# A change to a kernel

A Trainium2 kernel in Tile. Each change is traced through the code before it is run; then its result is given, and at the end why.

## The reference

~~~python
import numpy as np
def setup_inputs():
    N, E, D = 512, 65536, 1024
    return {
        "features": np.random.randn(N, D).astype(np.float32),
        "src": np.random.randint(0, N, size=(E,)).astype(np.int64),
        "dst": np.random.randint(0, N, size=(E,)).astype(np.int64),
        "w": np.random.randn(D, D).astype(np.float32),
    }
def reference(features, src, dst, w):
    N, D = features.shape
    src_feat = features[src]
    msg = src_feat @ w
    out = np.zeros((N, D), dtype=np.float32)
    np.add.at(out, dst, msg)
    return out.astype(np.float32)
import numpy as _np_drawn
_drawn = setup_inputs
def setup_inputs():
    _np_drawn.random.seed(125018694)
    return _drawn()
~~~

## The kernel

This version passes the check below.

~~~python
from contextlib import ExitStack
import concourse.bass as bass
import concourse.tile as tile
from concourse import bass_utils, mybir
from concourse._compat import with_exitstack
from concourse.masks import make_identity
F32 = mybir.dt.float32
F16 = mybir.dt.float16
BF16 = mybir.dt.bfloat16
F8 = mybir.dt.float8e5
F8E4 = mybir.dt.float8e4
I32 = mybir.dt.int32
I16 = mybir.dt.int16
U8 = mybir.dt.uint8
Alu = mybir.AluOpType
Act = mybir.ActivationFunctionType
DR = mybir.MatmulPerfMode.DoubleRow
P = 128
N = 512
D = 1024
E = 65536
NT = E // P
NS = N // P
ND = D // P
LANES = 4
KR = 32
KU = 25
HALVES = 2
HR = P // HALVES
BK = 4
BT = HALVES * BK
NB = NT // BT
WD, WS = 64, 32
NW = WS + WD
FAR = -(2.0 ** 39)
BITS = (2, 3, 4, 7, 8, 0)
CHUNKS = (32, 64, 96, 160, 160)
def count_in_full(ctx, tc, sb, ring, psum, raw, f_sb, w_sb, out):
    nc = tc.nc
    ident = sb.tile([P, P], F16, name="ident")
    make_identity(nc, ident[:])
    ft_sb = sb.tile([P, ND, NS, P], F16, name="ft_sb")
    h_sb = sb.tile([P, NS, D], F16, name="h_sb")
    for i in range(NS):
        ps = psum.tile([P, ND, P], F16, name="ft_ps", tag="bank")
        for m in range(ND):
            nc.tensor.transpose(ps[:, m, :], f_sb[:, i, m * P : (m + 1) * P], ident[:])
        nc.vector.tensor_copy(ft_sb[:, :, i, :], ps[:])
        for h in range(2):
            ps = psum.tile([P, 512], F32, name="h_ps", tag="bank")
            for m in range(ND):
                nc.tensor.matmul(
                    ps[:], ft_sb[:, m, i, :], w_sb[:, m, h * 512 : (h + 1) * 512], start=(m == 0), stop=(m == ND - 1)
                )
            nc.vector.tensor_copy(h_sb[:, i, h * 512 : (h + 1) * 512], ps[:])
    keys = sb.tile([P, 2, NT], I16, name="keys")
    low = sb.tile([P, NT], I16, name="low")
    bits = sb.tile([P, NT], I16, name="bits")
    nc.vector.tensor_copy(keys[:, 1, :], raw[:, 0, :, 0])
    nc.vector.tensor_copy(low[:], raw[:, 1, :, 0])
    nc.vector.tensor_scalar(keys[:, 0, :], low[:], 3, 7, op0=Alu.bitwise_and, op1=Alu.logical_shift_left)
    for m, right in ((384, 2), (28, 0), (96, 5)):
        nc.vector.tensor_scalar(bits[:], low[:], m, right, op0=Alu.bitwise_and, op1=Alu.logical_shift_right)
        nc.vector.tensor_tensor(keys[:, 0, :], keys[:, 0, :], bits[:], op=Alu.add)
    W = 4
    wide = sb.tile([P, N], I16, name="wide")
    nc.gpsimd.iota(wide[:], pattern=[[1, N]], base=0, channel_multiplier=0)
    zero = sb.tile([P, N], BF16, name="zero")
    nc.vector.memset(zero[:], 0.0)
    full = [psum.tile([P, N], F32, name=f"full{i}", tag="bank") for i in range(NS)]
    for i in range(NS):
        nc.tensor.matmul(full[i][:], zero[:, 0:P], zero[:], start=True, stop=False, skip_group_check=True)
    key = sb.tile([P, 2, W], I16, name="key")
    hot = sb.tile([P, 2, W, N], BF16, name="hot")
    with tc.For_i(0, NT, W) as t:
        nc.vector.tensor_copy(key[:, 0, :], keys[:, 0, bass.ds(t, W)])
        nc.vector.tensor_copy(key[:, 1, :], keys[:, 1, bass.ds(t, W)])
        for a in range(2):
            nc.vector.tensor_tensor(
                hot[:, a],
                wide[:].unsqueeze(1).broadcast_to([P, W, N]),
                key[:, a].unsqueeze(2).broadcast_to([P, W, N]),
                op=Alu.is_equal,
            )
        for u in range(W):
            for i in range(NS):
                nc.tensor.matmul(
                    full[i][:], hot[:, 0, u, i * P : (i + 1) * P], hot[:, 1, u, :],
                    start=False, stop=False, skip_group_check=True,
                )
    whole = sb.tile([P, N], I32, name="whole")
    part = sb.tile([P, N], I32, name="part")
    c16 = sb.tile([P, 2, NS, N], F16, name="c16")
    for i in range(NS):
        nc.tensor.matmul(full[i][:], zero[:, 0:P], zero[:], start=False, stop=True, skip_group_check=True)
        nc.vector.tensor_copy(whole[:], full[i][:])
        nc.vector.tensor_scalar(part[:], whole[:], 255, None, op0=Alu.bitwise_and)
        nc.vector.tensor_copy(c16[:, 0, i, :], part[:])
        nc.vector.tensor_scalar(part[:], whole[:], 8, None, op0=Alu.logical_shift_right)
        nc.vector.tensor_copy(c16[:, 1, i, :], part[:])
    for b in range(NS):
        o_sb = ring.tile([P, D], F32, name="o_full", tag="o_full", bufs=1)
        for h in range(2):
            ps = [psum.tile([P, 512], F32, name=f"part_ps{a}", tag="bank") for a in range(2)]
            for a in range(2):
                for i in range(NS):
                    nc.tensor.matmul(
                        ps[a][:], c16[:, a, i, b * P : (b + 1) * P], h_sb[:, i, h * 512 : (h + 1) * 512],
                        start=(i == 0), stop=(i == NS - 1),
                    )
            o = o_sb[:, h * 512 : (h + 1) * 512]
            nc.vector.tensor_copy(o, ps[0][:])
            nc.vector.scalar_tensor_tensor(o, ps[1][:], 256.0, o, op0=Alu.mult, op1=Alu.add)
        nc.sync.dma_start(out[b * P : (b + 1) * P, :], o_sb[:])
@with_exitstack
def kernel_body(
    ctx: ExitStack,
    tc: tile.TileContext,
    features: bass.AP,
    src: bass.AP,
    dst: bass.AP,
    w: bass.AP,
    out: bass.AP,
):
    nc = tc.nc
    sb = ctx.enter_context(tc.tile_pool(name="sb", bufs=1))
    ring = ctx.enter_context(tc.tile_pool(name="ring", bufs=4))
    acc = ctx.enter_context(tc.tile_pool(name="acc", bufs=1, space=bass.MemoryType.PSUM))
    psum = ctx.enter_context(tc.tile_pool(name="psum", bufs=6, space=bass.MemoryType.PSUM))
    order = ExitStack()
    order.enter_context(tc.manual_schedule())
    v = nc.vector
    raw = sb.tile([P, 2, NT, 4], I16, name="raw")
    src_v = src.rearrange("(p j) -> p j", p=P)
    dst_v = dst.rearrange("(p j) -> p j", p=P)
    for lo, hi in ((0, 32), (32, 128), (128, NT)):
        nc.sync.dma_start(raw[:, 0, lo:hi], dst_v[:, lo:hi].bitcast(I16))
        (nc.scalar if lo == 0 else nc.sync).dma_start(raw[:, 1, lo:hi], src_v[:, lo:hi].bitcast(I16))
    f_sb = sb.tile([P, NS, D], F16, name="f_sb")
    w_sb = sb.tile([P, ND, D], F16, name="w_sb")
    def load_f():
        for u in range(4):
            nc.gpsimd.dma_start(
                f_sb[32 * u : 32 * u + 32],
                features[128 * u : 128 * u + 128].rearrange("(k y i) d -> y k i d", k=4, i=NS),
            )
    def load_w(h):
        nc.gpsimd.dma_start(
            w_sb[:, 4 * h : 4 * h + 4, :],
            w[512 * h : 512 * h + 512, :].rearrange("(m p) d -> p m d", p=P),
        )
    row = sb.tile([P, 1], I16, name="row")
    nc.gpsimd.iota(row[:], pattern=[[0, 1]], base=0, channel_multiplier=1)
    shift = sb.tile([P, 5], I16, name="shift")
    nc.gpsimd.iota(shift[:], pattern=[[1, 5]], base=0, channel_multiplier=0)
    codes = sb.tile([P, 3, KR], BF16, name="codes")
    nc.gpsimd.memset(codes[:], 0.0)
    nc.gpsimd.memset(codes[:, 0, 10:11], FAR)
    nc.gpsimd.memset(codes[:, 1, 11:12], FAR)
    nc.gpsimd.memset(codes[:, 0:2, 22:23], 27.0 * 2.0**14)
    nc.gpsimd.memset(codes[:, 2, 23:24], -12.0 * 2.0**14)
    nc.gpsimd.memset(codes[:, 2, 24:25], 24.0 * 2.0**14)
    even = sb.tile([P, 2], F32, name="even")
    nc.gpsimd.memset(even[:], 0.0)
    for l in range(LANES):
        nc.gpsimd.memset(even[KR * l : KR * l + KR, l % 2 : l % 2 + 1], 1.0)
    ones = sb.tile([P, 1], F32, name="ones")
    nc.gpsimd.memset(ones[:], 1.0)
    feats = [sb.tile([P, max(CHUNKS) // BK, KR], I32, name=f"feat{a}") for a in range(2)]
    blank = sb.tile([P, P], BF16, name="blank")
    v.memset(blank[:], 0.0)
    for a in range(2):
        nc.scalar.copy(
            feats[a][:, :, KU:KR], blank[:].bitcast(I32)[:, 0:1].unsqueeze(2).broadcast_to([P, max(CHUNKS) // BK, KR - KU])
        )
    junk = psum.tile([P, 512], F32, name="junk", tag="bank")
    def warm(n):
        for _ in range(n):
            nc.tensor.matmul(
                junk[:], blank[0:HR, :], blank[0:HR, :].unsqueeze(1).broadcast_to([HR, 4, P]), start=True, stop=True
            )
    wbit = sb.tile([P, 5], I16, name="wbit")
    code_t = sb.tile([P, NW], BF16, name="code_t")
    code_2 = sb.tile([P, 2, NW], BF16, name="code_2")
    v.tensor_tensor(wbit[:], row[:].broadcast_to([P, 5]), shift[:], op=Alu.logical_shift_right)
    v.tensor_scalar(wbit[:], wbit[:], 1, None, op0=Alu.bitwise_and)
    for c in range(2):
        for o, x in (
            (codes[:, 0:2, c : c + 9 : 2], wbit[:].unsqueeze(1).broadcast_to([P, 2, 5])),
            (codes[:, 2, 12 + c : 12 + c + 9 : 2], wbit[:]),
        ):
            v.tensor_scalar(o, x, float(c), FAR, op0=Alu.is_equal, op1=Alu.mult)
    v.transpose(code_t[:], codes[:].rearrange("p g r -> p (g r)"))
    for a in range(2):
        v.tensor_scalar(code_2[:, a, :], code_t[:], even[:, a : a + 1], None, op0=Alu.mult)
    warm(8)
    todo = []
    ready = [0]
    credit = [0.0]
    def do():
        op, ns, z = todo.pop(0)
        op()
        credit[0] -= ns
        ready[0] = z or ready[0]
    def spend(ns):
        credit[0] += ns
        while todo and credit[0] >= todo[0][1]:
            do()
    def need(z):
        while ready[0] < z:
            do()
            credit[0] = max(credit[0], 0.0)
    def then(op, n, rate, z=None):
        todo.append((op, 70 + n * rate, z))
    raw8 = raw[:].rearrange("p a t x -> p a (t x)").bitcast(U8).rearrange("p a (t x) -> p a t x", x=8)
    pack = [sb.tile([P, 2, 2, max(CHUNKS) // BK, 2], I32, name=f"pack{a}") for a in range(2)]
    side = [sb.tile([P, max(CHUNKS) // BK, 2], I16, name=f"side{a}") for a in range(2)]
    rows = sb.tile([P, NT // BK, KR], I32, name="rows")
    rows8 = rows[:].rearrange("p g e -> p (g e)").bitcast(F8).rearrange("p (g e) -> p g e", e=P)
    def prep(a, lo, n):
        G = n // BK
        g0 = lo // BK
        feat = feats[a % 2][:, 0:G]
        f16 = feats[a % 2][:].rearrange("p g r -> p (g r)").bitcast(I16).rearrange("p (g r) -> p g r", r=2 * KR)[:, 0:G]
        x = pack[a % 2]
        x16 = x[:].rearrange("p h a g c -> p (h a g c)").bitcast(I16).rearrange(
            "p (h a g c) -> p h a g c", h=2, a=2, c=4)[:, :, :, 0:G]
        x8 = x[:].rearrange("p h a g c -> p (h a g c)").bitcast(U8).rearrange(
            "p (h a g c) -> p h a g c", h=2, a=2, c=8)[:, :, :, 0:G]
        w16 = side[a % 2][:, 0:G]
        def narrow(h):
            then(lambda: v.tensor_copy(
                x8[:, h, :, :, 0:4], raw8[:, :, lo : lo + n, h].rearrange("p a (g t) -> p a g t", t=BK)
            ), 2 * n, 0.52)
        def bit(q):
            left = 5 - BITS[q] % 8
            op = Alu.logical_shift_left if left >= 0 else Alu.logical_shift_right
            i = x16[:, BITS[q] // 8, 0:2 if q < 5 else 1]
            o = f16[:, :, 4 * q : 4 * q + 48].rearrange("p g (a z) -> p a g z", a=2)[:, :, :, 0:4] if q < 5 else f16[:, :, 20:24].unsqueeze(1)
            then(lambda: v.tensor_scalar(o, i, abs(left), 0x2020, op0=op, op1=Alu.bitwise_and), 2 * n if q < 5 else n, 0.26)
        def value(o, i, m, k):
            then(lambda: v.tensor_scalar(o, i, m, k, op0=Alu.bitwise_and, op1=Alu.bitwise_xor), n // 2, 0.26)
        dst, sr = x16[:, 0, 0, :, 0:2], x16[:, 0, 1, :, 0:2]
        narrow(0)
        narrow(1)
        value(f16[:, :, 44:46], dst, 0x6060, 0x0C0C)
        value(w16, dst, 0x0202, 0x0C0C)
        for h in range(2):
            then(lambda h=h: v.tensor_scalar(x16[:, h, :, :, 2:4], x16[:, h, :, :, 0:2], -1, None, op0=Alu.bitwise_xor), n, 0.26)
        value(f16[:, :, 46:48], sr, 0x6363, 0x0F0F)
        bit(0)
        bit(1)
        then(lambda: v.scalar_tensor_tensor(f16[:, :, 48:50], sr, 0x6060, w16, op0=Alu.bitwise_and, op1=Alu.bitwise_or), n // 2, 1.04)
        for q in range(2, 6):
            bit(q)
        step = 4 if a == 0 else 8
        for h in range(0, G, step):
            e = min(h + step, G)
            then(lambda h=h, e=e: v.transpose(
                rows[:, g0 + h : g0 + e].rearrange("p g r -> p (g r)"), feat[:, h:e].rearrange("p g r -> p (g r)")
            ), 32 * (e - h), 1.04, g0 + e)
    hot = [None] * NB
    def score(b):
        ps = [psum.tile([P, BK, NW], F32, name="score", tag="bank", padded_shape=[P, BK, 128]) for _ in range(HALVES)]
        for k in range(0, BK, 2):
            for a in range(HALVES):
                r = slice(HR * a, HR * a + HR)
                nc.tensor.matmul(
                    ps[a][:, k : k + 2, :], rows8[r, (b * BK + k) // 2, :], code_2[r], start=True, stop=True
                )
        return ps
    def clip(b, ps):
        hot[b] = []
        for a in range(HALVES):
            h = ring.tile([P, BK, NW], I32, name="hot", tag="hot", bufs=16)
            if (b % 5 in (0, 2) and a == 1):
                v.tensor_scalar(h[:], ps[a][:], 0.0, None, op0=Alu.max)
            else:
                nc.scalar.activation(h[:], ps[a][:], Act.Relu)
            hot[b].append(h)
        spend(400)
    cnt = [acc.tile([P, 256], F32, name=f"cnt{a}", tag=f"cnt{a}", padded_shape=[P, 512]) for a in range(HALVES)]
    begun = [False]
    def pair(o8, last):
        for a in range(HALVES):
            r = slice(HR * a, HR * a + HR)
            nc.tensor.matmul(
                cnt[a][:], o8[r, :, 4 * WD : 4 * NW], o8[r, :, 0 : 4 * WD], start=not begun[0], stop=last, perf_mode=DR
            )
        begun[0] = True
    def count(b):
        for t in range(HALVES):
            o8 = hot[b][t][:].rearrange("p k w -> p (k w)").bitcast(F8).rearrange("p (k c) -> p k c", k=BK)
            for k in range(0, BK, 2):
                pair(o8[:, k : k + 2], b == NB - 1 and t == HALVES - 1 and k == BK - 2)
    for a, n in enumerate(CHUNKS):
        prep(a, sum(CHUNKS[:a]), n)
    def before(b):
        return [c for c in range(NB) if min(c + (2 if c < 4 else 3), NB) == b]
    for b in range(NB + 1):
        for c in before(b):
            count(c)
        if b == NB:
            break
        need((b + 1) * BT // LANES)
        clip(b, score(b))
        warm((1 if b < 4 else 0))
        if b == 28:
            go = sb.tile([1, 1], I32, name="go")
            nc.gpsimd.tensor_copy(go[:], rows[0:1, ready[0] - 1, 0:1])
            load_f()
            load_w(0)
            load_w(1)
    v_i = sb.tile([P, 256], I32, name="v_i")
    dig_i = sb.tile([P, 2, NS, 256], I32, name="dig_i")
    sums = sb.tile([P, 3], F32, name="sums")
    spare = sb.tile([P, NS * 256], BF16, name="spare")
    def digit(j, i, c=slice(0, 256)):
        k = 3 * i + 12 * j
        if k == 21:
            v.tensor_scalar(dig_i[:, j, i, c], v_i[:, c], k, None, op0=Alu.logical_shift_right)
        else:
            v.tensor_scalar(dig_i[:, j, i, c], v_i[:, c], k, 7, op0=Alu.logical_shift_right, op1=Alu.bitwise_and)
    part = [sb.tile([P, P], F32, name=f"part{h}") for h in range(2)]
    half = (slice(0, P), slice(P, 256))
    for h, c in enumerate(half):
        nc.scalar.copy(part[h][:], cnt[0][:, c])
    for h, c in enumerate(half):
        v.tensor_tensor(v_i[:, c], part[h][:], cnt[1][:, c], op=Alu.add)
        digit(0, 0, c)
    digit(0, 1)
    whole = sb.tile([P, 256], F32, name="whole_f")
    for h, c in enumerate(half):
        v.tensor_tensor(whole[:, c], part[h][:], cnt[1][:, c], op=Alu.add)
    for i in range(2, NS):
        digit(0, i)
    for i in range(NS):
        digit(1, i)
    v.tensor_reduce(sums[:, 2:3], whole[:], axis=mybir.AxisListType.X, op=Alu.max)
    v.tensor_scalar(sums[:, 2:3], sums[:, 2:3], 2.0**24, 2.0**20, op0=Alu.is_ge, op1=Alu.mult)
    at_ps = [psum.tile([P, 512], F32, name=f"at{m}", tag="bank") for m in range(ND - 2)]
    at_ps += [acc.tile([P, 512], F32, name=f"at_last{a}", tag=f"cnt{a}") for a in range(2)]
    at_sb = sb.tile([P, ND, 2, 256], F16, name="at_sb")
    for j in range(2):
        c = slice(256 * j, 256 * j + 256)
        for i in range(NS):
            parts = [(m, 0, 256) for m in range(ND)]
            if i == j == 0:
                parts = [(m, lo, lo + P) for lo in (0, P) for m in range(ND - 2)] + parts[-2:]
            for m, lo, hi in parts:
                nc.tensor.matmul(
                    at_ps[m][:, 256 * j + lo : 256 * j + hi], f_sb[:, i, m * P : (m + 1) * P],
                    dig_i[:, j, i, lo:hi].bitcast(F8E4)[:, 0::4],
                    start=(i == j == lo == 0), stop=(i == NS - 1), skip_group_check=True,
                )
        for m in range(ND):
            if m % 2:
                v.tensor_scalar(at_sb[:, m, j, :].rearrange("p (u k y) -> p u k y", y=8, k=4), at_ps[m][:, c].rearrange("p (u y k) -> p u k y", y=8, k=4), 2.0**9, None, op0=Alu.mult)
            else:
                nc.scalar.activation(at_sb[:, m, j, :].rearrange("p (u k y) -> p u k y", y=8, k=4), at_ps[m][:, c].rearrange("p (u y k) -> p u k y", y=8, k=4), Act.Copy, scale=2.0**9)
        nc.scalar.activation(
            spare[:], dig_i[:, j].rearrange("p i c -> p (i c)"), Act.Copy, accum_out=sums[:, j : j + 1]
        )
    out_v = out.rearrange("(p j b) d -> j b p d", j=2, b=2)
    flag = sb.tile([1, 1], I32, name="flag")
    rs = sb.tile([P, 1], F32, name="rs")
    for n, (j, b) in enumerate(((0, 0), (0, 1), (1, 0), (1, 1))):
        for lo, hi in ((0, 512), (512, 1024)) if n < 3 else ((0, 512), (512, 768), (768, 896), (896, 1024)):
            ps = psum.tile([P, hi - lo], F32, name="o_ps", tag="bank", padded_shape=[P, 512])
            for m in range(ND):
                nc.tensor.matmul(
                    ps[:], at_sb[:, m, j, b * P : (b + 1) * P], w_sb[:, m, lo:hi], start=(m == 0), stop=(m == ND - 1)
                )
            o_sb = ring.tile([P, hi - lo], F32, name="o_sb", tag="o_sb", bufs=6, padded_shape=[P, 512])
            on_act = lo in (0, 768)
            (nc.scalar.copy if on_act else v.tensor_copy)(o_sb[:], ps[:])
            (nc.scalar if lo == 768 else nc.sync).dma_start(out_v[j, b, :, lo:hi], o_sb[:])
        if n == 0:
            v.tensor_reduce(rs[:], sums[:], axis=mybir.AxisListType.X, op=Alu.add)
        if n == 1:
            tot_ps = psum.tile([1, 1], F32, name="tot_ps", tag="bank", padded_shape=[P, 512])
            nc.tensor.matmul(tot_ps[:], rs[:], ones[:], start=True, stop=True)
            v.tensor_scalar(flag[:], tot_ps[:], float(E), None, op0=Alu.not_equal)
    order.close()
    over = nc.values_load(flag[0:1, 0:1], min_val=0, max_val=1)
    with tc.If(over > 0):
        count_in_full(ctx, tc, sb, ring, psum, raw, f_sb, w_sb, out)
_INS = ['features', 'src', 'dst', 'w']
_OUTS = [((512, 1024), 'float32')]
def kernel(**inputs):
    import numpy as _np
    import concourse.bacc as _bacc
    import concourse.tile as _tile
    from concourse import mybir as _mybir
    from concourse.bass_utils import run_bass_kernel_spmd as _run
    nc = _bacc.Bacc("TRN2", target_bir_lowering=False, num_devices=1)
    arrays, args = {}, []
    for name in _INS:
        a = _np.ascontiguousarray(inputs[name])
        if a.dtype.kind in "iu":
            a = a.astype(_np.int64)
        arrays[f"in_{name}_dram"] = a
        args.append(nc.dram_tensor(f"in_{name}_dram", a.shape, _mybir.dt.from_np(a.dtype), kind="ExternalInput").ap())
    for i, (shape, dtype) in enumerate(_OUTS):
        dt = _mybir.dt.from_np(_np.dtype(dtype))
        args.append(nc.dram_tensor(f"out_{i}_dram", shape, dt, kind="ExternalOutput").ap())
    with _tile.TileContext(nc) as tc:
        kernel_body(tc, *args)
    r = _run(nc, [arrays], core_ids=[0])
    got = tuple(r.results[0][f"out_{i}_dram"] for i in range(len(_OUTS)))
    return got[0]
~~~

## The check

Each version is built for the chip and then run in the instruction-level simulator with its race detector on. The run must end, and the outputs must be finite and agree with the reference within bounds. A version can fail by a data race, a semaphore race, a deadlock, NaN or inf, wrong values, a read of memory that it has not written, or a refusal by the build. The simulator fills memory that was never written with NaN and refuses most reads of bytes that still belong to an earlier tile. Tile gives a tile its slot at its first write; tiles of one tag take their slots in the order in which the code first writes them, while other ready work may be reordered; a deadlock over slots is found when the kernel is built.

## Change 1, to the kernel above

~~~diff
--- before.py
+++ after.py
@@ -25,16 +25,16 @@
 LANES = 4
 KR = 32
 KU = 25
-HALVES = 2
-HR = P // HALVES
 BK = 4
-BT = HALVES * BK
-NB = NT // BT
+SIZES = (2, 3, 3) + (5,) * 24
+NB = len(SIZES)
+MOST = 5
+FIRST = [sum(SIZES[:b]) for b in range(NB + 1)]
 WD, WS = 64, 32
 NW = WS + WD
 FAR = -(2.0 ** 39)
 BITS = (2, 3, 4, 7, 8, 0)
-CHUNKS = (32, 64, 96, 160, 160)
+CHUNKS = (32, 60, 100, 160, 160)
 def count_in_full(ctx, tc, sb, ring, psum, raw, f_sb, w_sb, out):
     nc = tc.nc
     ident = sb.tile([P, P], F16, name="ident")
@@ -125,8 +125,9 @@
     nc = tc.nc
     sb = ctx.enter_context(tc.tile_pool(name="sb", bufs=1))
     ring = ctx.enter_context(tc.tile_pool(name="ring", bufs=4))
-    acc = ctx.enter_context(tc.tile_pool(name="acc", bufs=1, space=bass.MemoryType.PSUM))
-    psum = ctx.enter_context(tc.tile_pool(name="psum", bufs=6, space=bass.MemoryType.PSUM))
+    banks = ExitStack()
+    acc = banks.enter_context(tc.tile_pool(name="acc", bufs=1, space=bass.MemoryType.PSUM))
+    psum = banks.enter_context(tc.tile_pool(name="psum", bufs=1, space=bass.MemoryType.PSUM))
     order = ExitStack()
     order.enter_context(tc.manual_schedule())
     v = nc.vector
@@ -160,10 +161,6 @@
     nc.gpsimd.memset(codes[:, 0:2, 22:23], 27.0 * 2.0**14)
     nc.gpsimd.memset(codes[:, 2, 23:24], -12.0 * 2.0**14)
     nc.gpsimd.memset(codes[:, 2, 24:25], 24.0 * 2.0**14)
-    even = sb.tile([P, 2], F32, name="even")
-    nc.gpsimd.memset(even[:], 0.0)
-    for l in range(LANES):
-        nc.gpsimd.memset(even[KR * l : KR * l + KR, l % 2 : l % 2 + 1], 1.0)
     ones = sb.tile([P, 1], F32, name="ones")
     nc.gpsimd.memset(ones[:], 1.0)
     feats = [sb.tile([P, max(CHUNKS) // BK, KR], I32, name=f"feat{a}") for a in range(2)]
@@ -173,15 +170,14 @@
         nc.scalar.copy(
             feats[a][:, :, KU:KR], blank[:].bitcast(I32)[:, 0:1].unsqueeze(2).broadcast_to([P, max(CHUNKS) // BK, KR - KU])
         )
-    junk = psum.tile([P, 512], F32, name="junk", tag="bank")
+    junk = psum.tile([P, 512], F32, name="junk", tag="bank0")
     def warm(n):
         for _ in range(n):
             nc.tensor.matmul(
-                junk[:], blank[0:HR, :], blank[0:HR, :].unsqueeze(1).broadcast_to([HR, 4, P]), start=True, stop=True
+                junk[:], blank[0:KR, :], blank[0:KR, :].unsqueeze(1).broadcast_to([KR, 4, P]), start=True, stop=True
             )
     wbit = sb.tile([P, 5], I16, name="wbit")
     code_t = sb.tile([P, NW], BF16, name="code_t")
-    code_2 = sb.tile([P, 2, NW], BF16, name="code_2")
     v.tensor_tensor(wbit[:], row[:].broadcast_to([P, 5]), shift[:], op=Alu.logical_shift_right)
     v.tensor_scalar(wbit[:], wbit[:], 1, None, op0=Alu.bitwise_and)
     for c in range(2):
@@ -191,8 +187,6 @@
         ):
             v.tensor_scalar(o, x, float(c), FAR, op0=Alu.is_equal, op1=Alu.mult)
     v.transpose(code_t[:], codes[:].rearrange("p g r -> p (g r)"))
-    for a in range(2):
-        v.tensor_scalar(code_2[:, a, :], code_t[:], even[:, a : a + 1], None, op0=Alu.mult)
     warm(8)
     todo = []
     ready = [0]
@@ -260,52 +254,55 @@
                 rows[:, g0 + h : g0 + e].rearrange("p g r -> p (g r)"), feat[:, h:e].rearrange("p g r -> p (g r)")
             ), 32 * (e - h), 1.04, g0 + e)
     hot = [None] * NB
-    def score(b):
-        ps = [psum.tile([P, BK, NW], F32, name="score", tag="bank", padded_shape=[P, BK, 128]) for _ in range(HALVES)]
-        for k in range(0, BK, 2):
-            for a in range(HALVES):
-                r = slice(HR * a, HR * a + HR)
-                nc.tensor.matmul(
-                    ps[a][:, k : k + 2, :], rows8[r, (b * BK + k) // 2, :], code_2[r], start=True, stop=True
-                )
+    def lane(l):
+        return slice(KR * l, KR * l + KR)
+    def score(b, l):
+        n = SIZES[b]
+        ps = psum.tile([P, n, NW], F32, name=f"score{l}", tag=f"bank{l}", padded_shape=[P, n, 512 // n])
+        for k in range(n):
+            nc.tensor.matmul(ps[:, k, :], rows8[lane(l), FIRST[b] + k, :], code_t[lane(l)], start=True, stop=True)
         return ps
-    def clip(b, ps):
-        hot[b] = []
-        for a in range(HALVES):
-            h = ring.tile([P, BK, NW], I32, name="hot", tag="hot", bufs=16)
-            if (b % 5 in (0, 2) and a == 1):
-                v.tensor_scalar(h[:], ps[a][:], 0.0, None, op0=Alu.max)
-            else:
-                nc.scalar.activation(h[:], ps[a][:], Act.Relu)
-            hot[b].append(h)
+    def clip(b, l, ps):
+        if l == 0:
+            hot[b] = ring.tile([P, LANES, SIZES[b], NW], I32, name="hot", tag="hot", padded_shape=[P, LANES, MOST, NW], bufs=4)
+        h = hot[b][:, l]
+        if (b > 3 and (l == 3 or (l == 1 and b % 3 == 0))):
+            v.tensor_scalar(h, ps[:], 0.0, None, op0=Alu.max)
+        else:
+            nc.scalar.activation(h, ps[:], Act.Relu)
         spend(400)
-    cnt = [acc.tile([P, 256], F32, name=f"cnt{a}", tag=f"cnt{a}", padded_shape=[P, 512]) for a in range(HALVES)]
-    begun = [False]
-    def pair(o8, last):
-        for a in range(HALVES):
-            r = slice(HR * a, HR * a + HR)
-            nc.tensor.matmul(
-                cnt[a][:], o8[r, :, 4 * WD : 4 * NW], o8[r, :, 0 : 4 * WD], start=not begun[0], stop=last, perf_mode=DR
-            )
-        begun[0] = True
-    def count(b):
-        for t in range(HALVES):
-            o8 = hot[b][t][:].rearrange("p k w -> p (k w)").bitcast(F8).rearrange("p (k c) -> p k c", k=BK)
-            for k in range(0, BK, 2):
-                pair(o8[:, k : k + 2], b == NB - 1 and t == HALVES - 1 and k == BK - 2)
+    cnt = [acc.tile([P, 256], F32, name=f"cnt{l}", tag=f"cnt{l}", padded_shape=[P, 512]) for l in range(LANES)]
+    seen = [0] * LANES
+    def count(q, l):
+        b, h, k = q
+        o8 = hot[b][:].rearrange("p l k w -> p l (k w)").bitcast(F8).rearrange("p l (k c) -> p l k c", k=SIZES[b])
+        o8 = o8[lane(l), 2 * h : 2 * h + 2, k]
+        nc.tensor.matmul(
+            cnt[l][:], o8[:, :, 4 * WD : 4 * NW], o8[:, :, 0 : 4 * WD],
+            start=seen[l] == 0, stop=seen[l] == NT // 2 - 1, perf_mode=DR,
+        )
+        seen[l] += 1
     for a, n in enumerate(CHUNKS):
         prep(a, sum(CHUNKS[:a]), n)
-    def before(b):
-        return [c for c in range(NB) if min(c + (2 if c < 4 else 3), NB) == b]
-    for b in range(NB + 1):
-        for c in before(b):
-            count(c)
-        if b == NB:
-            break
-        need((b + 1) * BT // LANES)
-        clip(b, score(b))
+    def pairs(b):
+        return [(b, h, k) for h in range(2) for k in range(SIZES[b])]
+    for b in range(NB + 2):
+        todo_c = pairs(b - 2) if b >= 2 else []
+        if b < NB:
+            need(FIRST[b + 1])
+        at = [0] * LANES
+        steps = len(todo_c)
+        for l in range(LANES):
+            if b < NB:
+                clip(b, l, score(b, l))
+            upto = steps * (l + 1) // LANES
+            for x in range(LANES):
+                y = min(steps, upto + (1 if x <= l else -1)) if l < LANES - 1 else steps
+                while at[x] < y:
+                    count(todo_c[at[x]], x)
+                    at[x] += 1
         warm((1 if b < 4 else 0))
-        if b == 28:
+        if b == 10:
             go = sb.tile([1, 1], I32, name="go")
             nc.gpsimd.tensor_copy(go[:], rows[0:1, ready[0] - 1, 0:1])
             load_f()
@@ -321,32 +318,35 @@
             v.tensor_scalar(dig_i[:, j, i, c], v_i[:, c], k, None, op0=Alu.logical_shift_right)
         else:
             v.tensor_scalar(dig_i[:, j, i, c], v_i[:, c], k, 7, op0=Alu.logical_shift_right, op1=Alu.bitwise_and)
-    part = [sb.tile([P, P], F32, name=f"part{h}") for h in range(2)]
+    part = [[sb.tile([P, P], F32, name=f"part{l}{h}") for h in range(2)] for l in range(LANES)]
+    whole = sb.tile([P, 256], F32, name="whole_f")
     half = (slice(0, P), slice(P, 256))
     for h, c in enumerate(half):
-        nc.scalar.copy(part[h][:], cnt[0][:, c])
+        for l in (0, 2):
+            nc.scalar.copy(part[l][h][:], cnt[l][:, c])
     for h, c in enumerate(half):
-        v.tensor_tensor(v_i[:, c], part[h][:], cnt[1][:, c], op=Alu.add)
+        for l in (1, 3):
+            v.tensor_tensor(part[l][h][:], part[l - 1][h][:], cnt[l][:, c], op=Alu.add)
+        v.tensor_tensor(v_i[:, c], part[1][h][:], part[3][h][:], op=Alu.add)
         digit(0, 0, c)
     digit(0, 1)
-    whole = sb.tile([P, 256], F32, name="whole_f")
     for h, c in enumerate(half):
-        v.tensor_tensor(whole[:, c], part[h][:], cnt[1][:, c], op=Alu.add)
+        nc.gpsimd.tensor_tensor(whole[:, c], part[1][h][:], part[3][h][:], op=Alu.add)
     for i in range(2, NS):
         digit(0, i)
     for i in range(NS):
         digit(1, i)
     v.tensor_reduce(sums[:, 2:3], whole[:], axis=mybir.AxisListType.X, op=Alu.max)
     v.tensor_scalar(sums[:, 2:3], sums[:, 2:3], 2.0**24, 2.0**20, op0=Alu.is_ge, op1=Alu.mult)
-    at_ps = [psum.tile([P, 512], F32, name=f"at{m}", tag="bank") for m in range(ND - 2)]
-    at_ps += [acc.tile([P, 512], F32, name=f"at_last{a}", tag=f"cnt{a}") for a in range(2)]
+    at_ps = [psum.tile([P, 512], F32, name=f"at{m}", tag=f"bank{m}") for m in range(4)]
+    at_ps += [acc.tile([P, 512], F32, name=f"at_last{l}", tag=f"cnt{l}") for l in range(4)]
     at_sb = sb.tile([P, ND, 2, 256], F16, name="at_sb")
     for j in range(2):
         c = slice(256 * j, 256 * j + 256)
         for i in range(NS):
             parts = [(m, 0, 256) for m in range(ND)]
             if i == j == 0:
-                parts = [(m, lo, lo + P) for lo in (0, P) for m in range(ND - 2)] + parts[-2:]
+                parts = [(m, lo, lo + P) for lo in (0, P) for m in range(4)] + parts[-4:]
             for m, lo, hi in parts:
                 nc.tensor.matmul(
                     at_ps[m][:, 256 * j + lo : 256 * j + hi], f_sb[:, i, m * P : (m + 1) * P],
@@ -364,9 +364,13 @@
     out_v = out.rearrange("(p j b) d -> j b p d", j=2, b=2)
     flag = sb.tile([1, 1], I32, name="flag")
     rs = sb.tile([P, 1], F32, name="rs")
+    turn = 0
     for n, (j, b) in enumerate(((0, 0), (0, 1), (1, 0), (1, 1))):
         for lo, hi in ((0, 512), (512, 1024)) if n < 3 else ((0, 512), (512, 768), (768, 896), (896, 1024)):
-            ps = psum.tile([P, hi - lo], F32, name="o_ps", tag="bank", padded_shape=[P, 512])
+            ps = (psum if turn < 4 else acc).tile(
+                [P, hi - lo], F32, name="o_ps", tag=f"bank{turn}" if turn < 4 else f"cnt{turn - 4}", padded_shape=[P, 512]
+            )
+            turn = (turn + 1) % 8
             for m in range(ND):
                 nc.tensor.matmul(
                     ps[:], at_sb[:, m, j, b * P : (b + 1) * P], w_sb[:, m, lo:hi], start=(m == 0), stop=(m == ND - 1)
@@ -378,10 +382,12 @@
         if n == 0:
             v.tensor_reduce(rs[:], sums[:], axis=mybir.AxisListType.X, op=Alu.add)
         if n == 1:
-            tot_ps = psum.tile([1, 1], F32, name="tot_ps", tag="bank", padded_shape=[P, 512])
+            tot_ps = acc.tile([1, 1], F32, name="tot_ps", tag="cnt3", padded_shape=[P, 512])
             nc.tensor.matmul(tot_ps[:], rs[:], ones[:], start=True, stop=True)
             v.tensor_scalar(flag[:], tot_ps[:], float(E), None, op0=Alu.not_equal)
     order.close()
+    banks.close()
+    psum = ctx.enter_context(tc.tile_pool(name="psum_full", bufs=6, space=bass.MemoryType.PSUM))
     over = nc.values_load(flag[0:1, 0:1], min_val=0, max_val=1)
     with tc.If(over > 0):
         count_in_full(ctx, tc, sb, ring, psum, raw, f_sb, w_sb, out)
~~~

### Trace

1. The diff, hunk by hunk.
 - Constants: HALVES, HR, BT go. SIZES = (2,3,3)+(5,)*24, NB = 27, FIRST holds prefix sums, CHUNKS becomes (32,60,100,160,160).
 - Pools: `acc` and `psum` enter `banks`, and `psum` drops from bufs=6 to bufs=1.
 - `even` and `code_2` go; `code_t` is used directly.
 - `junk` moves from tag "bank" to "bank0", and warm uses 32 rows.
 - `score`/`clip`/`count` work per lane: tags bank0..3 for scores, cnt0..3 for counts, and one `hot` tile per batch (bufs=4).
 - Main loop: counts lag by two batches and are interleaved with scores; the loads move to b == 10.
 - Evacuation: four `cnt` banks, `part[l][h]`, and `whole` computed on gpsimd.
 - `at_ps` uses bank0..3 and cnt0..3; `o_ps` takes turns over the eight; `tot_ps` uses cnt3.
 - After `order.close()`, `banks.close()` and a new 6-buffer pool for the full count.

2. Do the sizes agree? 2+3+3 = 8, and 24*5 = 120, so FIRST[27] = 128 = NT/4. The chunks sum to 512; in groups they are 8, 15, 25, 40, 40, with ends at 8, 23, 48, 88, 128. `need(FIRST[b+1])` asks 2, 5, 8, 13, ..., 128. For a=1, G=15 gives transpose steps of 8 and 7, so ready reaches 16 then 23. The last need, 128, is met by the last chunk. The largest chunk is still 160, so feats and pack keep 40 groups. This closes.

3. PSUM capacity: tags bank0..bank3 with bufs=1 make four banks and cnt0..cnt3 make four more: 8 of 8. A score tile for n=5 is padded to 5*102 = 510 fp32, for n=3 to 3*170 = 510, for n=2 to 2*256 = 512, so each fits in 2048 bytes, and each matmul writes 96 columns inside one bank. The space closes.

4. Row tiles: lane l reads partitions 32l..32l+31. The Trainium skill states that two TensorE writes from different row tiles of one tiling mode into one bank × quadrant collide. Scores of lane l go to bank{l}, counts of lane l to cnt{l}; warm uses rows 0..31 and bank0, the same row tile as lane 0. No two row tiles meet in a bank during the loop.

5. Slots of tag "bank0": who takes the single slot, in what order, and when is it given back? The first two writers in code order are:
 - `junk = psum.tile([P, 512], F32, name="junk", tag="bank0")`, first written by `warm(8)` before the loop.
 - `ps = psum.tile([P, n, NW], F32, name=f"score{l}", tag=f"bank{l}", ...)` with l=0, b=0, first written by the first score matmul.
 So junk takes the slot at `warm(8)`, and the score tile of (0,0) must wait until junk is released.

6. When is junk released? A tile's release depends on all of its accessors. Those of junk are the eight matmuls of `warm(8)`, and then the kept line `warm((1 if b < 4 else 0))`, which stands inside the loop after the lane loop. It runs at b = 0, 1, 2, 3, one matmul each into the same `junk[:]`. The last accessor of junk is therefore the warm matmul at b=3.

7. Run the first trip by hand, b=0: `todo_c` is empty; `need(2)` drains the prep; l=0 calls `score(0, 0)`, whose first matmul writes rows8 against code_t into a new bank0 tile. The slot is held by junk. Junk's release needs the warm matmul at b=0, which is written after score(0,0), score(0,1), score(0,2), score(0,3), and then those at b=1, 2 and 3, behind score(1,0), score(2,0), score(3,0). All are on TensorE inside `tc.manual_schedule()`, whose kept order places the score before the warm.

8. Could the warm matmuls be moved ahead of score(0,0), as ready work? `order.enter_context(tc.manual_schedule())` covers the whole stretch up to `order.close()`, so the written order stands on TensorE. The warm at b=0 sits behind score(0,0), which waits for a slot that only the b=3 warm frees. That is a cycle: score(0,0) → release of junk → warm at b=3 → score(0,0) in the queue. In the passing code six buffers of tag "bank" let junk keep one through b=3 while scores rotated in the other five; with bufs=1 there is no second slot. The finding is a deadlock over slot bank0.

9. Remaining places. `hot` has 4 slots; hot[b] is first written at b and last read at b+2, so at most three are live. Counts: for b=2, steps = 4; l=0 has upto 1, lane 0 runs to 2 and the others to 0; l=3 sets y = 4 for every lane. Per lane the total is 2*128 = 256 = NT//2, so stop falls on seen = 255. A lane's counts read all four l-slices h*2..h*2+1 of a batch two trips old, already clipped in program order, with dependencies tracked.

10. `code_t` without the parity mask: a score now contracts only the 32 rows of one lane, so the mask that separated two lanes of a 64-row half is not needed. `codes` has 3*32 = 96 columns, and `v.transpose` works in 32×32 blocks, so each 32-partition lane gets its own row-bit codes, as code_2 had.

11. Evacuation: `part[1][h]` and `part[3][h]` are written by VectorE with one PSUM operand each; gpsimd reads only SBUF, which is legal. `v_i` is I32 from F32 inputs as before. `whole` is fully written before `tensor_reduce`.

12. Tail tags: at0..3 take bank0..3 after the last scores, at_last0..3 take cnt0..3 after the count copies. o_ps turns 0..3 are bank0..3; `tot_ps` takes cnt3 after at_last3 has been read; turns 4, 5, 6, 7 take cnt0..3, the last after tot_ps is read by `flag`. No later tile of those tags is used after being succeeded, unlike junk.

13. SBUF growth: hot goes from 16*1536 = 24576 to 4*7680 = 30720 bytes, part from 1024 to 4096; about 9 KiB more against a total well below the limit.

14. Weighing: the one fault is junk in the single bank0 slot with uses at b = 0..3 behind score tiles of the same tag. It occurs on every schedule that keeps the manual order and at the first trip, before any value is computed. The forecast is a deadlock found while the kernel is built.

Verdict before the run: it deadlocks (chance of passing: 5 in 100).

### Result

The version deadlocked.

~~~text
DeadlockException: Deadlock detected!
Tile score0_139 (needed by I-140, InstMatmult from kernel.py::263) is waiting for a slot of tag 'bank0' of pool 'psum' (bufs=1); all of that tag's slots are held by junk_97.
If the tiles on a line above must be live at the same time, raise bufs= for their tag or give some of them another tag.
  line 413, in kernel: with _tile.TileContext(nc) as tc:
~~~

## Trying a fix

Steps 5 to 8 found it: `score0_139` waits for the one slot of `bank0`, held by `junk_97`, whose last writer is the warm matmul at b=3. A repair must end each junk tile with its own `warm` call; all eight banks are taken, so `bufs` cannot grow.

~~~diff
--- before.py
+++ after.py
@@ -171,6 +171,6 @@
             feats[a][:, :, KU:KR], blank[:].bitcast(I32)[:, 0:1].unsqueeze(2).broadcast_to([P, max(CHUNKS) // BK, KR - KU])
         )
-    junk = psum.tile([P, 512], F32, name="junk", tag="bank0")
     def warm(n):
+        junk = psum.tile([P, 512], F32, name="junk", tag="bank0") if n else None
         for _ in range(n):
             nc.tensor.matmul(
~~~

Each junk tile now has accessors from one call only, so `score(0, 0)` follows `warm(8)`, and the junk of b=0 to 3 follows the Relu that reads `score(b, 0)`. No wait points forward. `warm(0)` creates no unwritten tile, and PSUM stays at eight banks. The remaining risk is a fault that the deadlock hid, such as the 32-row DoubleRow counts, the padded `hot` view or the pool reopened after `banks.close()`. Chance of passing: 82 in 100.

The patched version passed the check.

The run confirms that the slot cycle on `bank0` is gone and that no later fault stopped the check; the patched version was not run on a chip. The patch cures the fault. Unlike in the first kernel, each loop warm must now wait for a Relu of its own batch, the one that reads `score(b, 0)`. "A repair must end each junk tile with its own `warm` call" is too narrow: dropping the loop's `warm` line also breaks the cycle.

## Why change 1 failed

The deciding rule is Tile's slot release: a tile keeps its slot until all of its accessors are done, so with `bufs=1` the next tile of the tag cannot be written before them. The message bears it out. In the first kernel the same calls of `warm` on one `junk` tile were harmless, because `bufs=6` on one tag left five slots for the scores.

On a chip. The build stops while the instructions are being ordered, so no program exists and nothing reaches a chip.

The trace in hindsight. Steps 5 to 8 decided it and hold; the message settles the question of step 8, which took the effect of `manual_schedule()` from its name, since its definition is not printed.

Step 13 says "well below the limit" without a sum. Step 12 lists turns 0 to 7, but there are ten `o_ps` tiles, so `bank0` and `bank1` are taken once more. The patched version keeps the code behind steps 2, 10, 11 and 12, and its run showed no second fault; for the failing version itself those steps are not run.

To carry over. When a shared tag is split into tags with `bufs=1`, list every tile on each new tag with its first write and its last access in program order. A tile whose last access, read or write, must come after the first write of the next tile on the tag keeps the only slot from that tile, and the build deadlocks.
